# A change to a kernel

A Trainium2 kernel in Tile. Each change is traced through the code before it is run; then its result is given, and at the end why.

## The inputs

From the reference program:

~~~python
D_MODEL = 1024
BATCH = 1
SEQ = 256
DEPTH = 2
N_A_LAYERS = DEPTH // 2
N_B_LAYERS = DEPTH - N_A_LAYERS
EPS = 1e-6
NEG_INF = -1e30
ROPE_THETA = 10000.0
GLA_HEADS = 4
GLA_DK = D_MODEL // (2 * GLA_HEADS)
GLA_DV = D_MODEL // GLA_HEADS
GLA_GATE_RANK = 16
GLA_TAU = 16.0
GLA_CHUNK = 64
GLA_IN = 2 * GLA_HEADS * GLA_DK + 2 * GLA_HEADS * GLA_DV + GLA_GATE_RANK
NSA_HEADS = 16
NSA_KV_HEADS = 4
NSA_GROUP = NSA_HEADS // NSA_KV_HEADS
NSA_HEAD_DIM = D_MODEL // NSA_HEADS
CMP_BLOCK = 32
CMP_STRIDE = 16
CMP_HIDDEN = 4 * NSA_HEAD_DIM
SEL_BLOCK = 64
SEL_TOPK = 16
WINDOW = 512
NSA_QCHUNK = 32
NSA_IN = NSA_HEADS * NSA_HEAD_DIM + 3 * NSA_HEADS
NSA_KV_OUT = 6 * NSA_KV_HEADS * NSA_HEAD_DIM
FORCE_SCORE = 1e4
FFN_DIM = 2816
CONV_WIDTH = 3
gather_blocks = jax.vmap(jax.vmap(lambda blocks, ix: blocks[ix]))
DEPTH_2 = 1
CHUNK = 64
N_META = 16
D_MIX = D_MODEL
M_HEADS = 4
M_HEAD_DIM = (D_MIX // 2) // M_HEADS
M_WIDTH = M_HEADS * M_HEAD_DIM
CONV_W = 4
F_HEADS = 8
def setup_inputs(seed=0):
    out = dict(first_inputs(seed))
    for name, value in second_inputs(seed + 1).items():
        if name != "x":
            out[name + "_2"] = value
    return out
def setup_inputs(seed=0):
    import zlib
    import numpy as np
    out = dict(_drawn_inputs(seed))
    spreads = {}
    factors = {'gla_norm': 3.693,
     'kv_norm': 8.0,
     'cmp_pe_k': 8.0,
     'cmp_pe_v': 6.925,
     'norm_mix_2': 4.118,
     'b_igate_2': 64.0,
     'm_out_norm_2': 21.805,
     'f_q_norm_2': 8.0,
     'f_k_norm_2': 8.0,
     'norm_ffn_2': 22.996}
    for name, (base, spread) in spreads.items():
        noise = np.random.default_rng([zlib.crc32(name.encode()), seed]).standard_normal(out[name].shape)
        drawn = base * np.exp(spread * noise) if base else spread * noise
        out[name] = __import__('jax').numpy.asarray(drawn.astype(out[name].dtype))
    for name, factor in factors.items():
        out[name] = (out[name] * factor).astype(out[name].dtype)
    return out
~~~

## The kernel

This version passes the check below. Parts that the changes do not touch are left out, as marked.

~~~python
from contextlib import ExitStack
import concourse.bass as bass
import concourse.tile as tile
from concourse import mybir
F32 = mybir.dt.float32
F32R = mybir.dt.float32r
BF = mybir.dt.bfloat16
I32 = mybir.dt.int32
U32 = mybir.dt.uint32
AF = mybir.ActivationFunctionType
ALU = mybir.AluOpType
AX = mybir.AxisListType.X
PSUM = bass.MemoryType.PSUM
D = 1024
KT = 8
T = 256
NMETA = 16
L2 = T + NMETA
FF = 2816
NF = FF // 128
EPS = 1e-6
NEG = -1e30
class Pack:
    def __init__(self):
        self.parts, self.at, self.n = [], {}, 0
    def add(self, name, a):
        import numpy as np
        a = np.asarray(a, dtype=np.float32).reshape(128, -1)
        self.at[name] = (self.n, self.n + a.shape[1])
        self.n += a.shape[1]
        self.parts.append(a)
    def array(self):
        import numpy as np
        return np.ascontiguousarray(np.concatenate(self.parts, axis=1))
GAINS = ("mix0", "gla", "ffn0", "kv", "mix1", "ffn1", "fin", "mix2", "ffn2")
GLA_LEVELS = (64, 32, 16, 8, 4, 2, 1)
MASKED = (16, 8, 4, 2, 1)
def prep(inp):
# ... lines 39 to 41 left out
    def cols(v):
        return v.reshape(-1, 128).T
    def wunits(w):
        k, f = w.shape
        return np.ascontiguousarray(w.reshape(k // 128, 128, f // 128, 128).transpose(2, 1, 0, 3)).reshape(f // 128, 128, k)
    def tunits(w):
        k, f = w.shape
        return np.ascontiguousarray(w.reshape(k // 256, 2, 128, f // 512, 512).transpose(3, 0, 2, 1, 4)).reshape(f // 512 * (k // 256), 128, 1024)
    A = {}
# ... lines 51 to 64 left out
    PG = Pack()
# ... lines 66 to 83 left out
    PN = Pack()
# ... lines 85 to 87 left out
    PN.add("cos", np.tile(np.cos(ang), (4, 1)))
    PN.add("sin", np.tile(np.sin(ang), (4, 1)))
# ... lines 90 to 119 left out
    PM = Pack()
# ... lines 121 to 142 left out
class Net:
    RAW, SPL = 4, 4
    TT = ((0, 128), (128, 128))
    TM = ((0, NMETA), (NMETA, 128), (NMETA + 128, 128))
    def __init__(self, tc, A, at, stack):
# ... lines 148 to 156 left out
        self.pp = stack.enter_context(tc.tile_pool(name="ps", bufs=8, space=PSUM))
# ... lines 158 to 163 left out
    def pool(self, name, stack=None, side=None):
        return (stack or self.es).enter_context(self.tc.tile_pool(name=name, bufs=1, side=side, reuse_waits="tile"))
    def t(self, pool, shape, dt=F32, tag=None, bufs=None):
        self.k += 1
        kw = {}
        if tag:
            kw["tag"] = tag
        if bufs:
            kw["bufs"] = bufs
        return pool.tile(shape, dt, name=f"{tag or 'v'}_{self.k}", **kw)
    def ps(self):
        self.k += 1
        return self.pp.tile([128, 512], F32, name=f"ps_{self.k}", tag="ps")
    def consts(self, name, pool):
        n = self.A[name].shape[1]
        t = self.t(pool, [128, n])
        self.nc.scalar.dma_start(t, self.A[name])
        self.ctiles[name] = t
    def cc(self, what, src="c0"):
        a, b = self.at[src][what]
        return self.ctiles[src][:, a:b]
    def tick(self, n=1):
        for _ in range(n):
            while self.bg:
                try:
                    next(self.bg[0])
                    break
                except StopIteration:
                    self.bg.pop(0)
    def drain(self):
        while self.bg:
            self.tick()
    def unit(self, ap):
        nc = self.nc
        raw = self.t(self.wp, [128, 1024], F32, tag="raw", bufs=self.RAW)
        nc.sync.dma_start(raw, ap)
        hi = self.t(self.wp, [128, 1024], F32R, tag="whi", bufs=self.SPL)
        nc.scalar.activation(hi, raw, AF.Copy)
        lo = self.t(self.wp, [128, 1024], F32R, tag="wlo", bufs=self.SPL)
        nc.vector.tensor_sub(lo, raw, hi.bitcast(F32))
        return hi, lo
    def split(self, hi, lo, src):
        self.nc.scalar.activation(hi, src, AF.Copy)
        self.nc.vector.tensor_sub(lo, src, hi.bitcast(F32))
    def mm3(self, o, lh, ll, rh, rl, first, last):
        nc = self.nc
        nc.tensor.matmul(o, lh, rh, start=first, stop=False)
        nc.tensor.matmul(o, lh, rl, start=False, stop=False)
        nc.tensor.matmul(o, ll, rh, start=False, stop=last)
    def unit_w(self, ap, xh, xl, n, o):
        hi, lo = self.unit(ap)
        for k in range(KT):
            s = slice(k * 128, (k + 1) * 128)
            self.mm3(o, hi[:, s], lo[:, s], xh[:, k, :n], xl[:, k, :n], k == 0, k == KT - 1)
    def gemm_w(self, units, xh, xl, n, evac, per=1, ticks=1):
        p = None
        for i in range(units.shape[0]):
            if i % per == 0:
                p = self.ps()
            self.unit_w(units[i], xh, xl, n, p[:, (i % per) * n:(i % per) * n + n])
            self.tick(ticks)
            if i % per == per - 1:
                evac(i // per, p)
# ... lines 227 to 239 left out
    def root(self, pool, v, n, scale):
        r = self.t(pool, [128, n])
        self.nc.gpsimd.tensor_scalar(r, v, scale, EPS, op0=ALU.mult, op1=ALU.add)
        self.nc.gpsimd.tensor_tensor(r, r, self.neg[:, :n], op=ALU.pow)
        return r
# ... lines 245 to 258 left out
    def open_right(self, gains, extra=()):
        self.right = ExitStack()
        self.rp = self.pool(f"right{self.k}", self.right, "right")
        self.gains = {}
        for g in gains:
            t = self.gains[g] = self.t(self.rp, [128, D])
            i = GAINS.index(g)
            self.nc.scalar.dma_start(t, self.A["gains"][i:i + 1].to_broadcast([128, D]))
    def close_right(self):
        self.right.close()
    def xt(self, pool=None, n=T, tag="xt"):
        return [self.t(pool or self.ap, [128, KT, n], F32R, tag=tag + c, bufs=1) for c in "hl"]
    def turn_half(self, xn, hi, lo, k, at):
        p = self.ps()
        for j in range(4):
            self.nc.tensor.transpose(p[:, j * 128:(j + 1) * 128], xn[:, j * 128:(j + 1) * 128], self.ident)
        src = p.rearrange("p (k t) -> p k t", k=4)
        self.split(hi[:, k:k + 4, at:at + 128], lo[:, k:k + 4, at:at + 128], src)
    class Norm:
        def __init__(self, net, x, dests, at=0):
            self.n, self.x, self.dests, self.at = net, x, dests, at
            self.src = x
            self.ss = net.t(net.rp, [128, 4])
            self.xn = {}
        def half(self, t, g):
            return self.x[:, t, g * 512:(g + 1) * 512]
        def square(self, ss, t, g, x):
            sq = self.n.t(self.n.rp, [128, 512], BF, tag="sq", bufs=1)
            self.n.nc.vector.scalar_tensor_tensor(sq, x, 1.0 / D, x, op0=ALU.mult, op1=ALU.mult, accum_out=ss[:, 2 * t + g:2 * t + g + 1])
        def stat(self, t, g):
            self.square(self.ss, t, g, self.half(t, g))
        def pow(self, v):
            r = self.n.t(self.n.rp, [128, 1], tag="nr", bufs=4)
            self.n.nc.gpsimd.tensor_tensor(r, v, self.n.neg[:, 0:1], op=ALU.pow)
            return r
        def root(self, t):
            v = self.n.t(self.n.rp, [128, 1], tag="nv", bufs=4)
            self.n.nc.gpsimd.tensor_scalar(v, self.ss[:, 2 * t:2 * t + 1], self.ss[:, 2 * t + 1:2 * t + 2], EPS, op0=ALU.add, op1=ALU.add)
            return self.pow(v)
        def scale(self, t, i):
            for g in range(2):
                c = slice(g * 512, (g + 1) * 512)
                xn = self.xn[t, g, i] = self.n.t(self.n.rp, [128, 512], tag="xn", bufs=3)
                self.n.nc.vector.scalar_tensor_tensor(xn, self.src[:, t, c], self.rs[t], self.n.gains[self.dests[i][0]][:, c],
                                                      op0=ALU.mult, op1=ALU.mult)
        rs = {}
        def start(self, t):
            self.rs = {**self.rs, t: self.root(t)}
            self.scale(t, 0)
        def turn(self, t, g, i=0):
            _, hi, lo = self.dests[i]
            self.n.turn_half(self.xn[t, g, i], hi, lo, 4 * g, self.at + t * 128)
        def second(self):
            for t in range(2):
                self.scale(t, 1)
                yield
                for g in range(2):
                    self.turn(t, g, 1)
                    yield
    class Norm2(Norm):
        def __init__(self, net, x, dests, at):
            super().__init__(net, x, dests, at)
            self.s2 = net.t(net.rp, [128, 4])
            self.src = net.t(net.rp, [128, 2, D])
        def square(self, ss, t, g, x):
            sq = self.n.t(self.n.rp, [128, 512], BF, tag="sq", bufs=1)
            self.n.nc.scalar.activation(sq, x, AF.Square, scale=1.0 / 32.0, accum_out=ss[:, 2 * t + g:2 * t + g + 1])
        def stat(self, t, g):
            c = slice(g * 512, (g + 1) * 512)
            self.n.nc.vector.tensor_mul(self.src[:, t, c], self.half(t, g), self.n.gains["fin"][:, c])
            self.square(self.ss, t, g, self.half(t, g))
            self.square(self.s2, t, g, self.src[:, t, c])
        def root(self, t):
            nc = self.n.nc
            r = self.r = super().root(t)
            v = self.n.t(self.n.rp, [128, 1], tag="nv", bufs=4)
            nc.gpsimd.tensor_scalar(v, self.s2[:, 2 * t:2 * t + 1], self.s2[:, 2 * t + 1:2 * t + 2], r, op0=ALU.add, op1=ALU.mult)
            nc.gpsimd.tensor_scalar(v, v, r, EPS, op0=ALU.mult, op1=ALU.add)
            r2 = self.pow(v)
            nc.gpsimd.tensor_mul(r2, r2, r)
            return r2
        def start(self, t):
            super().start(t)
            self.n.nc.scalar.activation(self.x[:, t], self.src[:, t], AF.Copy, scale=self.r)
    def add_half(self, nrm, t, g, p):
        h = nrm.half(t, g)
        self.nc.vector.tensor_add(h, p, h)
        nrm.stat(t, g)
    class Residual:
        def __init__(self, net, units, xh, xl):
            self.n, self.units, self.xh, self.xl = net, units, xh, xl
            self.ps = None
            self.done = 0
        def prod(self, ps, t, u, un):
            hi, lo = un
            for j in range(2):
                k, s = 2 * u + j, slice(512 * j, 512 * j + 512)
                a = slice(t * 128, t * 128 + 128)
                self.n.mm3(ps[t], self.xh[:, k, a], self.xl[:, k, a], hi[:, s], lo[:, s], k == 0, k == KT - 1)
        def step(self):
            if not self.ps:
                self.ps = [self.n.ps() for _ in range(2)]
            un = self.n.unit(self.units[self.done])
            for t in range(2):
                self.prod(self.ps, t, self.done, un)
            self.done += 1
        def finish(self, nrm, fill=None):
            n = self.n
            while self.done < 4:
                self.step()
                n.tick()
            for t in range(2):
# ... lines 371 to 391 left out
        def prod(i):
            a = slice(tt[i][0], tt[i][0] + 128)
            for u in range(4):
                for j in range(2):
                    k, s = 2 * u + j, slice(512 * j, 512 * j + 512)
                    self.mm3(ps[i], xh[:, k, a], xl[:, k, a], un[u][0][:, s], un[u][1][:, s], k == 0, k == KT - 1)
        for i in range(len(tt) - 1):
            prod(i)
        def rest():
            prod(len(tt) - 1)
            return ps
# ... lines 403 to 419 left out
    def gla(self):
        nc = self.nc
        with ExitStack() as es:
# ... lines 423 to 439 left out
            E = {}
# ... lines 441 to 443 left out
            def view(a, m):
                return a.rearrange("p (n u m) -> p n u m", u=2, m=m)
# ... lines 446 to 465 left out
            def decay(m):
                n = 512 // m
                e = E[m] = self.t(sp, [128, 1024])
                ev, bv = view(e, m), view(bf, m)
                r = bv[:, :, 0, m - 1:m].to_broadcast([128, n, m])
                nc.vector.tensor_sub(ev[:, :, 0], r, bv[:, :, 0])
                nc.vector.tensor_sub(ev[:, :, 1], bv[:, :, 1], r)
                nc.scalar.activation(e, e, AF.Exp, scale=1.0 / 16.0)
            def evac_a(i, p):
                if i == 0:
                    nc.vector.tensor_copy(aT, p[:16, :T])
                    self.bg.append(decays())
                    return
                w, h = divmod(i - 1, 4)
                if w == 0:
                    nc.scalar.activation(qk[:, 0, h], p[:, :T], AF.Copy)
                else:
                    nc.scalar.activation(qk[:, 1, h], p[:, :T], AF.Copy, scale=128.0 ** -0.5)
# ... lines 484 to 562 left out
            def evac_b(g, ps):
                for t in range(2):
                    s = slice((g % 2) * 512, (g % 2) * 512 + 512)
                    if g < 2:
                        nc.scalar.activation(v[:, t, s], ps[t], AF.Copy)
                    else:
                        nc.scalar.activation(rg[:, t, s], ps[t], AF.Silu)
# ... lines 570 to 577 left out
    def ffn(self, l, after, lead):
        nc = self.nc
        with ExitStack() as es:
# ... lines 581 to 603 left out
            def prod(f, t, g):
                hi, lo = un[f]
                s, w = slice(t * 128, t * 128 + 128), slice(512 * g, 512 * g + 512)
                self.mm3(ps[t][g], gh[:, f, s], gl[:, f, s], hi[:, w], lo[:, w], f == 0, f == NF - 1)
            un = {}
            LAST = 4
# ... lines 610 to 641 left out
    def load_w1(self, i):
        if i < 8:
            n, i = "kv"[i // 4], i % 4
            w = self.w1[n, i] = self.t(self.rp, [128, 4, 256])
            self.nc.sync.dma_start(w, self.A[f"cw1{n}"][:, 4 * i:4 * i + 4])
    def before_nsa(self):
        self.open_right(["kv", "mix1"])
        self.consts("cn", self.kp)
        self.kh, self.kl = self.xt(self.rp, tag="kt")
        self.w1 = {}
        return lambda: self.Norm(self, self.x, [("kv", self.kh, self.kl), ("mix1", self.xh, self.xl)])
    def nsa(self):
        nc = self.nc
        cn = lambda n: self.cc(n, "cn")
        with ExitStack() as es:
# ... lines 657 to 672 left out
            gt = self.t(sp, [128, 2, 48])
            pcT = self.t(sp, [128, 2, T])
            mm = lambda o, l, rr, first=False, last=False: nc.tensor.matmul(o, l, rr, start=first, stop=last, skip_group_check=True)
            def rope(dst, raw):
                p = self.ps()
                nc.tensor.matmul(p, cn("rot"), raw.rearrange("p j t -> p (j t)"), start=True, stop=True)
                u = self.t(sp, [128, 2, T], tag="rp", bufs=1)
                nc.vector.tensor_mul(u, p.rearrange("p (j t) -> p j t", j=2), cn("sin")[:, None, :].to_broadcast([128, 2, T]))
                nc.gpsimd.tensor_mul(dst, raw, cn("cos")[:, None, :].to_broadcast([128, 2, T]))
                nc.vector.tensor_add(dst, dst, u)
            def rope_later(*a):
                yield
                rope(*a)
                yield
            xs = {}
            def spread(n, raw):
                yield
                xx = xs[n] = [self.t(sp, [128, 520]) for i in range(2)]
                nc.gpsimd.memset(xx[1][:, 512:], 0.0)
                for e in range(2):
                    p = self.ps()
                    nc.tensor.matmul(p, cn(f"dup{e}"), raw.rearrange("p j t -> p (j t)"), start=True, stop=True)
                    src = p.rearrange("p (j b s u) -> p j b s u", j=2, b=16, u=2)
                    for par in range(2):
                        r = slice(64 * par, 64 * par + 64)
                        for i in range(2):
                            nc.vector.tensor_add(xx[i][:, :512].rearrange("p (j e b s) -> p j e b s", j=2, e=2, s=8)[r, :, e],
                                                 src[r, :, :, :, par],
                                                 cn(f"pe{n}")[r, 8 * i:8 * i + 8][:, None, None, :].to_broadcast([64, 2, 16, 8]))
                yield
            def compress(n):
                xx = xs[n]
                ph = self.ps()
                for jj in range(16):
                    src = xx[jj // 8].rearrange("p (n s) -> p n s", s=8)[:, jj // 8:jj // 8 + 64, jj % 8]
                    for u in range(2):
                        mm(ph[:, u * 64:(u + 1) * 64], w1[n, jj // 4][:, jj % 4, u * 128:(u + 1) * 128], src, jj == u == 0, jj == 15)
                    if jj % 4 == 3:
                        yield
                gT = self.t(sp, [128, 2, 64], tag="geT", bufs=1)
                nc.scalar.activation(gT.rearrange("p u n -> p (u n)"), ph[:, :128], AF.Gelu_apprx_tanh)
                yield
                p = self.ps()
                if n == "k":
                    for u in range(2):
                        nc.tensor.matmul(p[:, :64], cn("w2k")[:, u * 128:(u + 1) * 128], gT[:, u], start=u == 0, stop=u == 1)
                    for par in range(2):
                        r = slice(64 * par, 64 * par + 64)
                        nc.vector.tensor_copy(kc[r, :, par, :15], p[r, :64].rearrange("p (j u n) -> p j u n", j=2, u=2)[:, :, par, :15])
                    yield
                    return
                for h in range(4):
                    for u in range(2):
                        nc.tensor.matmul(p[:15, h * 64:(h + 1) * 64], gT[:, u, h * 16:h * 16 + 15], cn("w2v")[:, u * 64:(u + 1) * 64],
                                         start=u == 0, stop=u == 1)
                nc.vector.tensor_copy(vc[:15], p[:15, :256])
                yield
                p = self.ps()
                nc.tensor.matmul(p[:, :256], cn("rep")[:16], vc, start=True, stop=True)
                for j in range(2):
                    nc.vector.tensor_mul(vblk[:, 4 * j:4 * j + 4],
                                         p[:, j * 128:(j + 1) * 128].rearrange("p (u d) -> p u d", u=2)[:, None].to_broadcast([128, 4, 2, 64]),
                                         cn("blk").rearrange("p (g u) -> p g u", u=2)[:, :, :, None].to_broadcast([128, 4, 2, 64]))
                yield
            def evac_kv(i, p):
                raw = self.t(sp, [128, 2, T], tag="kraw", bufs=2)
                nc.scalar.activation(raw.rearrange("p j t -> p (j t)"), p, AF.Copy)
                self.bg.insert(0, spread("kv"[i], raw) if i < 2 else rope_later(kT[:, i - 2], raw))
                if i < 2:
                    self.bg.append(compress("kv"[i]))
            ps = self.rest()
            for t in range(2):
                nc.scalar.activation(vs[:, t], ps[t], AF.Copy)
            sec = self.nrm.second()
            self.bg.append(sec)
            self.gemm_w(self.A["kv_a"], kh, kl, T, evac_kv, per=2, ticks=2)
            for _ in sec:
                pass
            p = self.ps()
            self.unit_w(self.A["nsa_q"][0], xh, xl, T, p[:, :T])
            def gates(p):
                e = self.t(sp, [48, T])
                nc.scalar.activation(e, p[:48, :T], AF.Exp, scale=-1.0)
                yield
                p = self.ps()
                for t in range(2):
                    nc.tensor.transpose(p[:, t * 48:(t + 1) * 48], e[:, t * 128:(t + 1) * 128], self.ident[:48, :48])
                gf = gt.rearrange("p t c -> p (t c)")
                nc.vector.tensor_scalar(gf, p[:, :96], 1.0, None, op0=ALU.add)
                nc.vector.reciprocal(gf, gf)
                yield
            self.bg.append(gates(p))
            def comp(j):
                pc = [self.ps() for _ in range(2)]
                ct = self.t(sp, [128, T], tag="ct", bufs=1)
                for i in range(2):
                    for g in range(2):
                        f = 2 * i + g
                        nc.tensor.matmul(pc[i][32 * f:32 * f + 32, :T], kc[:, j].rearrange("p u n -> p (u n)"), qT[:, 4 * j + f],
                                         start=True, stop=True, tile_position=(0, 32 * f))
                    a = slice(64 * i, 64 * i + 64)
                    nc.scalar.activation(ct[a], pc[i][a, :T], AF.Copy)
                yield
                p = self.ps()
                for t in range(2):
                    nc.tensor.transpose(p[:, t * 128:(t + 1) * 128], ct[:, t * 128:(t + 1) * 128], self.ident)
                sc = self.t(sp, [128, 2, 8, 16], tag="csc", bufs=1)
                full = [128, 2, 8, 16]
                m = self.t(sp, [128, 16], tag="cm", bufs=1)
                flat = sc.rearrange("p t h n -> p (t h) n")
                mk = lambda n: cn(n).rearrange("p (t n) -> p t n", t=2)[:, :, None].to_broadcast(full)
                mb = m[:, :, None].to_broadcast([128, 16, 16])
                nc.vector.tensor_add(sc, p[:, :256].rearrange("p (t h n) -> p t h n", t=2, h=8), mk("cmask"))
                nc.vector.tensor_reduce(m, flat, axis=AX, op=ALU.max)
                nc.vector.tensor_sub(flat, flat, mb)
                nc.scalar.activation(sc, sc, AF.Exp)
                yield
                nc.vector.tensor_mul(sc, sc, mk("cones"))
                nc.vector.tensor_reduce(m, flat, axis=AX, op=ALU.add)
                nc.vector.tensor_scalar(m, m, 1e-30, None, op0=ALU.max)
                nc.vector.reciprocal(m, m)
                m3 = m.rearrange("p (t h) -> p t h", t=2)
                nc.vector.tensor_mul(m3, m3, gt[:, :, 8 * j:8 * j + 8])
                nc.vector.tensor_mul(flat, flat, mb)
                yield
                p = self.ps()
                for t in range(2):
                    nc.tensor.transpose(p[:, t * 128:(t + 1) * 128], sc[:, t].rearrange("p h n -> p (h n)"), self.ident)
                nc.scalar.activation(pcT[:, j], p[:, :T], AF.Copy)
                yield
            S, SC, PT, PO, P0 = {}, {}, {}, {}, {}
            def scores(h):
                f, par = divmod(h, 2)
                j = f // 4
                r = slice(64 * par, 64 * par + 64)
                b1, b0 = self.ps(), self.ps()
                for br in range(2):
                    mm(b1[:, br * 256:(br + 1) * 256], qr[r, f, 128:], kT[r, br, j], br == 0)
                mm(b1.rearrange("p (u k) -> p u k", u=2)[:, :, 128:], bid, bcm[:, None, :].to_broadcast([128, 2, 128]), last=True)
                for br in range(2):
                    mm(b0[:, br * 128:(br + 1) * 128], qr[r, f, :128], kT[r, br, j, :128], br == 0)
                mm(b0[:, :256], bid, bcm[:, None, :].to_broadcast([128, 2, 128]), last=True)
                m = self.t(s2, [128, 2, 2], tag="sm", bufs=3)
                if par == 0:
                    SC[f] = self.t(s2, [128, 2, 2, 2], tag="ssum", bufs=3)
                s = SC[f]
                pr = {}
                for t, b, n in ((1, b1, 256), (0, b0, 128)):
                    bv = b[:, :2 * n].rearrange("p (u k) -> p u k", u=2)
                    nc.vector.tensor_reduce(m[:, t], bv, axis=AX, op=ALU.max)
                    nc.vector.tensor_scalar(m[:, t], m[:, t], -1.0, None, op0=ALU.mult)
                    q = pr[t] = self.t(s2, [128, 2, n], tag=f"p{t}", bufs=3)
                    for br in range(2):
                        nc.scalar.activation(q[:, br], bv[:, br], AF.Exp, bias=m[:, t, br:br + 1], accum_out=s[:, t, br, par:par + 1])
                S[h] = pr
                if par:
                    nc.vector.reciprocal(s, s)
                    nc.vector.tensor_mul(s, s, gt[:, :, 16:48].rearrange("p t (b f h) -> p t b f h", b=2, h=2)[:, :, :, f])
            def turned(h):
                f, par = divmod(h, 2)
                pr = S.pop(h)
                p1 = self.ps()
                for c in range(2):
                    for br in range(2):
                        nc.tensor.transpose(p1[:, (2 * c + br) * 128:(2 * c + br + 1) * 128], pr[1][:, br, c * 128:(c + 1) * 128], self.ident)
                if par == 0:
                    P0[f] = self.ps()
                p0 = P0[f]
                for br in range(2):
                    nc.tensor.transpose(p0[:, (2 * par + br) * 128:(2 * par + br + 1) * 128], pr[0][:, br], self.ident)
                t1 = PT[h] = self.t(s2, [128, 2, 2, 128], tag="pt1", bufs=3)
                nc.scalar.activation(t1.rearrange("p c u k -> p (c u k)"), p1, AF.Copy)
                if par:
                    t0 = PT[f, 0] = self.t(s2, [128, 2, 2, 128], tag="pt0", bufs=2)
                    nc.vector.tensor_copy(t0.rearrange("p h u k -> p (h u k)"), p0)
            def values(f):
                j = f // 4
                po = self.ps().rearrange("p (t u h d) -> p t u h d", t=2, u=2, h=2)
                t0 = PT.pop((f, 0))
                for par in range(2):
                    t1 = PT.pop(2 * f + par)
                    hk = 2 * j + par
                    for br in range(2):
                        c = slice(br * 256 + hk * 64, br * 256 + hk * 64 + 64)
                        mm(po[:, 1, br, par], t1[:, 0, br], vs[:, 0, c], par == br == 0)
                        mm(po[:, 1, br, par], t1[:, 1, br], vs[:, 1, c])
                        mm(po[:, 0, br, par], t0[:, par, br], vs[:, 0, c], last=True)
                u = self.t(s2, [128, 2, 2, 2, 64], tag="ou", bufs=2)
                fl = lambda a: a.rearrange("p t u h d -> p (t u h) d")
                nc.vector.tensor_mul(fl(u), fl(po), SC.pop(f).rearrange("p t u h -> p (t u h)")[:, :, None].to_broadcast([128, 8, 64]))
                o = PO[f] = self.t(s2, [128, 2, 128], tag="os", bufs=2)
                nc.gpsimd.tensor_add(o.rearrange("p t (h d) -> p t h d", h=2), u[:, :, 0], u[:, :, 1])
            def outs(f):
                o = PO.pop(f)
                p = self.ps()[:, :T]
                mm(p, vblk[:, f].rearrange("p u d -> p (u d)"), pcT[:, f // 4], True)
                for t in range(2):
                    mm(p[:, t * 128:(t + 1) * 128], o[:, t], self.ident, last=True)
                self.split(oh[:, f], ol[:, f], p)
            def heads():
                LA = 1
                for h in range(16 + 2 * LA + 3):
                    if h < 16:
                        scores(h)
                        yield
                    i = h - LA
                    if 0 <= i < 16:
                        turned(i)
                    i = h - LA - 2
                    if 0 <= i < 16 and i % 2 == 0:
                        values(i // 2)
                    i = h - LA - 4
                    if 0 <= i < 16 and i % 2 == 0:
                        outs(i // 2)
                    yield
            qu = self.A["nsa_q"][1:]
            qp = {}
            def query(f):
                i, j = divmod(f, 2)
                if j == 0:
                    qp[i] = self.ps()
                self.unit_w(qu[f], xh, xl, T, qp[i][:, j * T:(j + 1) * T])
                if j:
                    q = qT[:, 2 * i:2 * i + 2]
                    nc.scalar.activation(q.rearrange("p j t -> p (j t)"), qp.pop(i), AF.Copy, scale=0.125)
            def ropes(i):
                rope(qr[:, 2 * i:2 * i + 2], qT[:, 2 * i:2 * i + 2])
            for f in range(4):
                query(f)
                self.tick()
                if f == 2:
                    ropes(0)
            self.drain()
            self.close_right()
            self.open_right(["ffn1"])
            s2 = self.pool("nsa2", es)
            oh, ol = self.xt(s2)
            res = self.Residual(self, self.A["nsa_o"], oh, ol)
            c0, c1 = comp(0), comp(1)
            self.bg += [c0, c1]
            hg = heads()
            step = lambda: next(hg, None)
            query(4)
            ropes(1)
            self.tick()
            step()
            step()
            query(5)
            self.tick()
            step()
            step()
            self.tick()
            query(6)
            ropes(2)
            self.tick()
            step()
            step()
            query(7)
            self.tick()
            step()
            step()
            ropes(3)
            for h in range(4, 16):
                self.tick()
                step()
                step()
                if h in (8, 12, 15):
                    res.step()
            for _ in hg:
                pass
            nrm = self.Norm(self, self.x, [("ffn1", self.xh, self.xl)])
            res.finish(nrm)
    def before_mix2(self):
        nc = self.nc
        self.open_right(["fin", "mix2"])
        meta = self.t(self.rp, [NMETA, D])
        nc.scalar.dma_start(meta, self.A["meta"])
        def make():
            ss = self.t(self.rp, [NMETA, 1])
            sq = self.t(self.rp, [NMETA, D])
            nc.scalar.activation(sq, meta, AF.Square, accum_out=ss)
            r = self.rstd(self.rp, ss, 1, 1.0 / D)
            nc.vector.scalar_tensor_tensor(sq, meta, r, self.gains["mix2"][:NMETA], op0=ALU.mult, op1=ALU.mult)
            p = self.ps()
            for k in range(KT):
                nc.tensor.transpose(p[:, k * NMETA:(k + 1) * NMETA], sq[:, k * 128:(k + 1) * 128], self.ident[:NMETA, :NMETA])
            self.split(self.xh[:, :, :NMETA], self.xl[:, :, :NMETA], p[:, :KT * NMETA].rearrange("p (k t) -> p k t", k=KT))
            return self.Norm2(self, self.x, [("mix2", self.xh, self.xl)], NMETA)
        return make
    def mix2(self):
        nc = self.nc
        cm = lambda n: self.cc(n, "cm")
        with ExitStack() as es:
            sp = self.pool("mix2", es)
            self.consts("cm", sp)
            bcm = self.t(sp, [128, 128], BF)
            bid = self.t(sp, [128, 128], BF)
            nc.gpsimd.tensor_copy(bcm, cm("causal"))
            nc.gpsimd.tensor_copy(bid, self.ident)
            sel = self.t(sp, [128, 12], F32R)
            nc.vector.tensor_copy(sel, cm("sel"))
            gqk = self.t(sp, [128, 1])
            nc.vector.scalar_tensor_tensor(gqk, cm("g_q"), 0.125, cm("g_k"), op0=ALU.mult, op1=ALU.mult)
            xh, xl = self.xh, self.xl
            TM = self.TM
            G = self.t(sp, [128, L2])
            Gh = self.t(sp, [128, L2], F32R)
            Gl = self.t(sp, [128, L2], F32R)
            gT = self.t(sp, [128, 3, 128])
            ones = self.t(sp, [128, L2])
            nc.gpsimd.memset(ones, 1.0)
            fkT = self.t(sp, [128, 4, L2])
            fqT = self.t(sp, [128, 4, T])
            fv = self.t(sp, [128, 3, 512])
            mT = self.t(sp, [128, 8, L2])
            mv = self.t(sp, [128, 3, 4, 129])
            so = self.t(sp, [128, 2, 512])
            nc.gpsimd.memset(mv[:, :, :, 128:129], 1.0)
            yh, yl = self.xt(sp)
            E = [self.t(sp, [128, 4, T]) for _ in range(3)]
            STEPS = ((NMETA, 0), (128, 0), (128, 128))
            def gates(p):
                zb = self.t(sp, [128, L2])
                e = self.t(sp, [128, L2])
                nc.scalar.activation(zb, p[:, :L2], AF.Identity, bias=cm("bias"))
                nc.scalar.activation(e, zb, AF.Abs)
                nc.scalar.activation(e, e, AF.Exp, scale=-1.0)
                nc.scalar.activation(e, e, AF.Ln, bias=1.0)
                nc.vector.scalar_tensor_tensor(e, zb, 0.0, e, op0=ALU.min, op1=ALU.subtract)
                nc.vector.tensor_tensor_scan(G, ones, e, 0.0, op0=ALU.mult, op1=ALU.add)
                b0 = self.t(sp, [4, L2])
                nc.vector.tensor_copy(b0, G[32:36])
                nc.vector.tensor_sub(G[0:4], zb[0:4], b0)
                nc.vector.tensor_tensor_scan(b0, ones[0:4], G[0:4], 0.0, op0=ALU.mult, op1=ALU.max)
                nc.vector.tensor_copy(G[96:100], b0)
                self.split(Gh, Gl, G)
                for _ in range(4):
                    yield
                p = self.ps()
                for i, (a, n) in enumerate(TM):
                    nc.tensor.transpose(p[:n, i * 128:(i + 1) * 128], G[:, a:a + n], self.ident)
                nc.vector.tensor_copy(gT[:, 1:], p[:, 128:384].rearrange("p (i c) -> p i c", i=2))
                nc.vector.tensor_copy(gT[:NMETA, 0], p[:NMETA, 0:128])
                yield
                for h2 in range(2):
                    p = self.ps()
                    for j in range(2):
                        h = 2 * h2 + j
                        sl = sel[:, 8 + h:9 + h].to_broadcast([128, 128])
                        o = p[:, j * T:(j + 1) * T]
                        nc.tensor.matmul(o, sl, Gh[:, NMETA:], start=True, stop=False)
                        nc.tensor.matmul(o, sl, Gl[:, NMETA:], start=False, stop=True)
                        for i, (rows, c0) in enumerate(STEPS):
                            nc.vector.tensor_scalar(E[i][:rows, h, c0:], o[:rows, c0:], gT[:rows, i, h:h + 1], 0.0,
                                                    op0=ALU.subtract, op1=ALU.max)
                    yield
            def weights():
                for i, (rows, c0) in enumerate(STEPS):
                    e = E[i][:rows, :, c0:]
                    nc.scalar.activation(e, e, AF.Exp, scale=-1.0)
                    if i:
                        d = E[i][:, :, c0:c0 + 128]
                        nc.gpsimd.tensor_mul(d, d, cm("upper")[:, None, :].to_broadcast([128, 4, 128]))
                yield
                for h in range(4):
                    p, pm = self.ps(), self.ps()
                    q = mT[:, h, NMETA:]
                    nc.tensor.matmul(pm[:NMETA, :T], mT[:, 4 + h, :NMETA], q, start=True, stop=True)
                    nc.tensor.matmul(p[:, :T], mT[:, 4 + h, NMETA:NMETA + 128], q, start=True, stop=True)
                    nc.tensor.matmul(p[:, T:T + 128], mT[:, 4 + h, NMETA + 128:], q[:, 128:], start=True, stop=True)
                    for (rows, c0), e, src in zip(STEPS, E, (pm[:NMETA, :T], p[:, :T], p[:, T:T + 128])):
                        e = e[:rows, h, c0:]
                        nc.vector.scalar_tensor_tensor(e, src, 128.0 ** -0.5, e, op0=ALU.mult, op1=ALU.mult)
                    yield
            cq = cm("cqk").rearrange("p (f j) -> p f j", j=4)
            def evac_w(i, p):
                if i == 0:
                    self.bg.append(gates(p))
                    return
                i -= 1
                w = cq[:, i]
                o = self.t(sp, [128, L2], tag="cv", bufs=2)
                s = p[:, :L2]
                nc.scalar.activation(o, s, AF.Copy, scale=w[:, 3:4])
                for j in (2, 1, 0):
                    d = 3 - j
                    nc.vector.scalar_tensor_tensor(o[:, d:], s[:, :L2 - d], w[:, j:j + 1], o[:, d:], op0=ALU.mult, op1=ALU.add)
                nc.scalar.activation(mT[:, i], o, AF.Silu)
            def head_norm(ps, tt, dst, gain):
                n = len(tt)
                ss = self.t(sp, [128, n, 8])
                for i, p in enumerate(ps):
                    sq = self.t(sp, [128, 512], tag="fsq", bufs=2)
                    nc.scalar.activation(sq, p, AF.Square)
                    nc.vector.tensor_reduce(ss[:, i], sq.rearrange("p (h d) -> p h d", h=8), axis=AX, op=ALU.add)
                r = self.rstd(sp, ss.rearrange("p i h -> p (i h)"), 8 * n, 1.0 / 64)
                fs = []
                for i, p in enumerate(ps):
                    f = self.t(sp, [128, 8, 64], tag="fn", bufs=3)
                    nc.vector.tensor_mul(f, p.rearrange("p (h d) -> p h d", h=8),
                                         r[:, 8 * i:8 * i + 8][:, :, None].to_broadcast([128, 8, 64]))
                    fs.append(f)
                yield
                o = 0
                for f, (a, m) in zip(fs, tt):
                    q = self.ps()
                    for j in range(4):
                        nc.tensor.transpose(q[:, j * 128:j * 128 + m], f[:m, 2 * j:2 * j + 2].rearrange("p h d -> p (h d)"),
                                            self.ident[:m, :m])
                    src = q.rearrange("p (j t) -> p j t", j=4)[:, :, :m]
                    if gain is None:
                        nc.scalar.activation(dst[:, :, o:o + m], src, AF.Copy)
                    else:
                        nc.scalar.activation(dst[:, :, o:o + m], src, AF.Copy, scale=gain)
                    o += m
                yield
            mm = lambda o, l, rr, first=False, last=False: nc.tensor.matmul(o, l, rr, start=first, stop=last, skip_group_check=True)
            FP, FT, FO = {}, {}, {}
            def fox(h):
                f, par = divmod(h, 2)
                r = slice(64 * par, 64 * par + 64)
                b = self.ps()
                o1, o0 = b[:, :L2], b[:, L2:L2 + 144]
                mm(o1, fqT[r, f, 128:], fkT[r, f], True)
                mm(o0, fqT[r, f, :128], fkT[r, f, :144])
                sl = sel[:, h:h + 1].to_broadcast([128, 128])
                for gg in (Gh, Gl):
                    mm(o1, sl, gg)
                    mm(o0, sl, gg[:, :144])
                mm(o1[:, 144:], bid, bcm)
                mm(o0[:, 16:], bid, bcm, last=True)
                m = self.t(sp, [128, 2], tag="fm", bufs=3)
                s = self.t(sp, [128, 2], tag="fs", bufs=3)
                nc.vector.tensor_reduce(m[:, 1:], o1, axis=AX, op=ALU.max)
                nc.vector.tensor_reduce(m[:, :1], o0, axis=AX, op=ALU.max)
                nc.vector.tensor_scalar(m, m, -1.0, None, op0=ALU.mult)
                pp = self.t(sp, [128, 416], tag="fp", bufs=3)
                for t, (u, w) in enumerate(((L2, 144), (0, L2))):
                    nc.scalar.activation(pp[:, u:u + w], b[:, u:u + w], AF.Exp, bias=m[:, t:t + 1], accum_out=s[:, t:t + 1])
                nc.vector.reciprocal(s, s)
                for t, (u, w) in enumerate(((L2, 144), (0, L2))):
                    nc.vector.tensor_scalar(pp[:, u:u + w], pp[:, u:u + w], s[:, t:t + 1], None, op0=ALU.mult)
                FP[h] = pp
            def fox_t(h):
                pp = FP.pop(h)
                q, q2 = self.ps(), self.ps()
                nc.tensor.transpose(q2[:NMETA, 0:128], pp[:, L2:L2 + 16], self.ident)
                nc.tensor.transpose(q2[:NMETA, 128:256], pp[:, 0:16], self.ident)
                nc.tensor.transpose(q[:, 0:128], pp[:, L2 + 16:], self.ident)
                nc.tensor.transpose(q[:, 128:256], pp[:, 16:144], self.ident)
                nc.tensor.transpose(q[:, 256:384], pp[:, 144:L2], self.ident)
                pt = self.t(sp, [128, 384], tag="fpt", bufs=3)
                pm = self.t(sp, [NMETA, 256], tag="fpm", bufs=3)
                nc.scalar.activation(pt, q[:, :384], AF.Copy)
                nc.vector.tensor_copy(pm, q2[:NMETA, :256])
                FT[h] = pt, pm
            def fox_v(h):
                f, par = divmod(h, 2)
                pt, pm = FT.pop(h)
                if par == 0:
                    FO[f] = self.ps()
                po = FO[f]
                r = slice(64 * par, 64 * par + 64)
                c = slice(64 * h, 64 * h + 64)
                mm(po[r, :T], fv[:, 1, c], pt[:, :256], True)
                mm(po[r, 128:T], fv[:, 2, c], pt[:, 256:])
                mm(po[r, :T], fv[:NMETA, 0, c], pm, last=True)
                if par == 1:
                    self.split(yh[:, 4 + f], yl[:, 4 + f], FO.pop(f)[:, :T])
            def foxes():
                for h in range(10):
                    if h < 8:
                        fox(h)
                    if 2 <= h:
                        fox_v(h - 2)
                    if 1 <= h < 9:
                        fox_t(h - 1)
                    yield
# ... lines 1151 to 1195 left out
            def evac_fv(g, ps):
                for i in range(3):
                    nc.scalar.activation(fv[:, i], ps[i], AF.Copy)
            def evac_mv(g, ps):
                for i in range(3):
                    nc.scalar.activation(mv[:, i, :, :128], ps[i].rearrange("p (h d) -> p h d", h=4), AF.Copy)
            def evac_mo(g, ps):
                for i in range(2):
                    nc.scalar.activation(so[:, i], ps[i], AF.Exp, scale=-1.0)
                    nc.vector.tensor_scalar(so[:, i], so[:, i], 1.0, None, op0=ALU.add)
                    nc.vector.reciprocal(so[:, i], so[:, i])
# ... lines 1207 to 1218 left out
            self.open_right(["ffn2"])
            res = self.Residual(self, self.A["m_o"], yh, yl)
            fx = foxes()
            for i, _ in enumerate(fx):
                self.tick()
                if i in (2, 5, 7, 9):
                    res.step()
            self.drain()
            nrm = self.Norm(self, self.x, [("ffn2", self.xh, self.xl)])
            res.finish(nrm)
    def peer(self, out):
        nc = self.nc
        NB = 16
        x, xh, xl = self.x, self.xh, self.xl
        with ExitStack() as es:
# ... lines 1234 to 1240 left out
            H = {}
            def hq(q):
                if q not in H:
                    H[q] = self.t(hb if q == 2 else hp, [128, 32, T], tag="H", bufs=1 if q == 2 else 2)
                return H[q]
            def u_pair(c):
                p = self.ps()
                for j in range(2):
                    self.unit_w(self.A["p_u"][2 * c + j], xh, xl, T, p[:, j * T:(j + 1) * T])
                    self.tick()
                q, i = divmod(2 * c, 32)
                nc.scalar.activation(hq(q)[:, i:i + 2].rearrange("p i t -> p (i t)"), p, AF.Gelu)
            ys = {}
            VL = 4
            def v_prod(c, un, w, t, g):
                s, d = slice(t * 128, t * 128 + 128), slice(512 * g, 512 * g + 512)
                self.mm3(ys[t, g], w[0][:, s], w[1][:, s], un[0][:, d], un[1][:, d], c == 0, c == 127)
            def v_load(c, bufs=2):
                un = self.unit(self.A["p_v"][c])
                if not ys:
                    for t in range(2):
                        for g in range(2):
                            ys[t, g] = self.ps()
                w = [self.t(sp, [128, T], F32R, tag="W" + k, bufs=VL) for k in "hl"]
                self.split(*w, H[c // 32][:, c % 32])
                return un, w
            def v_chunk(c):
                un, w = v_load(c)
                for t in range(2):
                    for g in range(2):
                        v_prod(c, un, w, t, g)
            def gates_batch(half, b, op):
# ... lines 1273 to 1276 left out
                B = self.t(op, [128, 128, NB], BF, tag="B", bufs=1)
# ... lines 1278 to 1305 left out
                def top16(v, ix, src, n):
                    nc.vector.max(v[:, 0:8], src)
                    nc.vector.max_index(ix[:, 0:8], v[:, 0:8], src)
                    rest = self.t(kp, [128, n], tag=f"rest{n}", bufs=2)
                    nc.vector.match_replace(rest, v[:, 0:8], src, -3.0e38)
                    nc.vector.max(v[:, 8:16], rest)
                    nc.vector.max_index(ix[:, 8:16], v[:, 8:16], rest)
# ... lines 1313 to 1407 left out
            def phase(fs, half=None):
                n = len(fs)
                bb = list(range(T // NB)) if half is not None else []
                for i, f in enumerate(fs):
                    f()
                    while bb and len(bb) > (T // NB) * (n - 3 - i) / (n - 2):
                        gates_batch(half, bb.pop(0), op)
            U = lambda a, b: [lambda c=c: u_pair(c) for c in range(a, b)]
            V = lambda a, b: [lambda c=c: v_chunk(c) for c in range(a, b)]
# ... lines 1417 to 1431 left out
def tile_network(tc, A, at, out):
    with ExitStack() as es:
        n = Net(tc, A, at, es)
        n.begin()
        n.gla()
        with ExitStack() as es2:
            n.kp = n.pool("nsac", es2)
            n.ffn(0, n.before_nsa, lambda: n.lead(A["kv_b"], n.kh, n.kl, n.TT))
            n.nsa()
        n.ffn(1, n.before_mix2, lambda: n.lead(A["m_t"], n.xh, n.xl, n.TM))
        n.mix2()
        n.peer(out)
def kernel(**inputs):
# ... lines 1445 to 1450 left out
    A = {k[3:]: nc.dram_tensor(k, v.shape, mybir.dt.from_np(v.dtype), kind="ExternalInput").ap() for k, v in arrays.items()}
    out = nc.dram_tensor("out_x", (T, D), F32, kind="ExternalOutput").ap()
# ... lines 1453 to 1457 left out
~~~

## The check

Each version is built for the chip and then run in the instruction-level simulator with its race detector on. The run must end, and the outputs must be finite and agree with the reference within bounds. A version can fail by a data race, a semaphore race, a deadlock, NaN or inf, wrong values, a read of memory that it has not written, or a refusal by the build. The simulator fills memory that was never written with NaN and refuses most reads of bytes that still belong to an earlier tile. Tile gives a tile its slot at its first write; tiles of one tag take their slots in the order in which the code first writes them, while other ready work may be reordered; a deadlock over slots is found when the kernel is built.

## Change 1, to the kernel above

~~~diff
--- before.py
+++ after.py
@@ -870,7 +870,7 @@
                     mm(p[:, t * 128:(t + 1) * 128], o[:, t], self.ident, last=True)
                 self.split(oh[:, f], ol[:, f], p)
             def heads():
-                LA = 1
+                LA = 3
                 for h in range(16 + 2 * LA + 3):
                     if h < 16:
                         scores(h)
@@ -884,6 +884,8 @@
                     i = h - LA - 4
                     if 0 <= i < 16 and i % 2 == 0:
                         outs(i // 2)
+                        if i in (2, 6, 10):
+                            res.step()
                     yield
             qu = self.A["nsa_q"][1:]
             qp = {}
@@ -936,8 +938,6 @@
                 self.tick()
                 step()
                 step()
-                if h in (8, 12, 15):
-                    res.step()
             for _ in hg:
                 pass
             nrm = self.Norm(self, self.x, [("ffn1", self.xh, self.xl)])
~~~

### Trace

1. Hunks in order.
 - Hunk 1: `LA = 1` becomes `LA = 3`. The loop runs `range(25)` instead of `range(21)`. It shifts `turned`, `values` and `outs`, and so the lifetimes of tags `p0`, `p1`, `ssum`, `pt1`, `pt0`, `os` and of the `ps` banks.
 - Hunk 2: `res.step()` is called inside `heads` after `outs` for i in (2, 6, 10). It touches `res.ps`, `raw`/`whi`/`wlo`, `oh` and `ol`.
 - Hunk 3: the calls at h in (8, 12, 15) go.

2. Trips of `heads`.
 - h=0: `scores(0)` only.
 - h=3: `scores(3)`, then `turned(0)`.
 - h=5: `scores(5)`, `turned(2)`, `values(0)`.
 - h=7: `scores(7)`, `turned(4)`, `values(1)`, `outs(0)`.
 - h=18: `turned(15)`.
 - h=19: `values(7)`.
 - h=21: `outs(7)`.
 - h=22 to 24: empty.
 Every head is handled once, and `for _ in hg` runs the tail from h=16.

3. Are three slots enough for `q = pr[t] = self.t(s2, ..., tag=f"p{t}", bufs=3)`? At h=3 heads 0, 1 and 2 hold the slots, and head 0's last readers, the transposes in `turned(0)`, stand after `scores(3)` in the code. So four are live in code order against three slots, and this needs following to its end.

4. The first write of head 3's `p1` is the `AF.Exp` on ScalarE, which must wait for `turned(0)` to read. What do those transposes need? They need `pr` of head 0, already written; `self.ident`; and banks for `p1` and `P0[0]`. None of these comes from head 3's Exp. The matmuls of `scores(3)` write `b1` and `b0` and need no `p` slot, so TensorE reaches the transposes even in plain code order. They read head 0, its slots fall free, and the Exp runs. The ScalarE copy into `pt1` may queue behind that Exp, but the slot's release does not need the copy. The DVE `reciprocal(s, s)` queued after the Exps also holds up nothing that the transposes need. No cycle follows from this pair.

5. Can the banks close the cycle instead? `ps` has 8.
 - When `turned(h-3)` asks for a bank, `b1` and `b0` of head h stay held until the waiting Exp; `res.ps` holds 2 from h=9 on.
 - For even i, `p1` and `P0` are new: 2+2+2 = 6.
 - For odd i, `P0` is already held and `p1` is new, again 6.
 - `po` and the bank of `outs` come later in the code, and earlier ones empty through earlier work.
 - `qp[3]` is open during h=2, where no `turned` runs yet, and closes in `query(7)` before h=3.
 - `comp` takes its banks in ticks between trips, after the preceding `turned`, and copies them out.
 Six of eight leaves room.

6. The other tags.
 - `ssum`, 3 slots: `SC[f]` starts at trip 2f and ends in `values(f)` at 2f+5. At trip 6, f=3 needs the slot of f=0, freed at trip 5. It fits exactly.
 - `pt1`, 3 slots: `turned(2)` at trip 5 makes the third, before `values(0)`; `turned(3)` at trip 6 reuses head 0's. The distance from `turned` to `values` does not depend on LA.
 - `pt0`, `os`: two each. At trip 7 `values(1)` writes the second `os` and `outs(0)` then reads the first.
 - `sm` is local to `scores`.

7. Does `res.step()` read `oh` before it is written? Step u reads k = 2u and 2u+1.
 - i=2 (h=9): `outs(1)` has just run, so oh 0 and 1 exist; u=0.
 - i=6 (h=13): `outs(3)`; u=1 reads 2 and 3.
 - i=10 (h=17): `outs(5)`; u=2 reads 4 and 5.
 - `while self.done < 4` in `finish` makes u=3 after h=21 wrote 6 and 7.
 `res` is bound before `hg = heads()`, so the closure finds it. `start` falls only on k=0, and each `res.ps` tile has a bank to itself, so the rule that the Trainium skill's PSUM page gives, that a starting matmul clears its whole bank's bits in the quadrants written, hurts no other group.

8. Inputs of the shifted work. `pcT[:, 0]` is written by tick 4 and `pcT[:, 1]` by tick 8 (h=6 of the driving loop); `outs(0)` now runs at h=7 and `outs(4)` at h=15. `ropes(1)` precedes `scores(4)`, `ropes(2)` precedes `scores(8)` and `ropes(3)` precedes `scores(12)`; `scores` has not moved. Nothing is read early.

9. Space and operands: no `bufs` or shape changes, and no new instruction kind appears. The rest of `finish` is left out; it receives the same `done == 3` as before.

10. Weighing. The riskiest access is head h's Exp into the slot that head h-3 still holds. It closes with `nc.tensor.transpose(..., pr[1][:, br, ...], self.ident)`, which depends on nothing from head h. The slot shortage costs overlap, not correctness. The remaining doubt is how the builder handles that shortage; the forecast is a pass.

Verdict before the run: it passes the check (chance of passing: 85 in 100).

### Result

The version passed the check.

## Why change 1 passed

A near version read memory that it had not written, or went out of bounds:

~~~text
RuntimeError: Attempt to read data for sbuf tensor xth_629_4011 (id: 524) accessed memory that's potentially conflicting with
  - v_80_492 (line 173, 
~~~

From that version to this one:

~~~diff
--- before.py
+++ after.py
@@ -885,4 +885,6 @@
                     if 0 <= i < 16 and i % 2 == 0:
                         outs(i // 2)
+                        if i in (2, 6, 10):
+                            res.step()
                     yield
             qu = self.A["nsa_q"][1:]
@@ -937,6 +939,4 @@
                 step()
                 step()
-                if h in (9, 13, 15):
-                    res.step()
             for _ in hg:
                 pass
~~~

The Residual needs `oh[:, 2u]` and `oh[:, 2u+1]` before step u, and with `LA = 3` `outs(f)` runs at trip 2f+7.

The near version kept `res.step()` in the driving loop at h in (9, 13, 15). The first two steps are in time: `outs(1)` runs at trip 9 and `outs(3)` at trip 13. The third, at h=15, reads slices 4 and 5, but trip 15 has only run `outs(4)`; `outs(5)` comes at trip 17. Slice 5 of the tile was still unwritten. The message names `xth_629_4011`, tag `xt` plus `h`, conflicting with the earlier tile `v_80_492`. It does not print the slice; slice 5 of `oh` is the likely one.

This version ties each step to its producer: `if i in (2, 6, 10): res.step()` stands directly after `outs(i // 2)`. Steps 0, 1 and 2 follow `outs(1)`, `outs(3)` and `outs(5)`, at trips 9, 13 and 17. The fourth is left to `while self.done < 4` in `finish`, after `for _ in hg`.

The rule is from the code and the check: dependencies follow the order in which the code writes and reads, so a read placed before its write does not wait for that write and meets what the bytes hold until then, here the earlier tile's, and the simulator refused the read.

The three `p0`/`p1` slots suffice because `turned(h-3)` needs nothing from head h.

On a chip. No chip run of this version is shown, and a pass in the simulator leaves that open.

The trace in hindsight. The forecast was right, and step 7 decided it by matching each `res.step()` with the `outs` before it. One detail there is false: "after h=21 wrote 6 and 7"; `outs(6)` runs at h=19 and h=21 writes only slice 7. The conclusion holds. Step 10 calls the `p` slot "the riskiest access"; the near run shows it was the read of `oh`. The other counts hold on recount: 25 trips, six banks in step 5, `ssum` reused at trip 6 after trip 5, `pcT` at ticks 4 and 8. Step 10's doubt about the slot shortage is settled by the pass: the build found no deadlock with three `p` slots.

To carry over. When a lookahead in a generator grows, recompute the trip at which each slice is written, and check every consumer placed by a fixed loop index outside the generator against it, the last one included.
